# A change to a kernel

A Trainium2 kernel in raw Bass. Each change is traced through the code before it is run; then its result is given, and at the end why.

## The inputs

From the reference program:

~~~python
D_MODEL = 1024
BATCH = 1
SEQ = 1024
DEPTH = 1
DEC_BATCH = 1
DEC_SEQ = 32
PAST_LEN = 256
CHUNK = 64
A_HEADS = 8
A_DK = 128
A_DV = 128
A_WIDTH = A_HEADS * A_DK
POOL_WINDOWS = (2, 4, 8, 16)
POOL_GROUPS = 4
POOL_GDIM = 128
B_WIDTH = POOL_GROUPS * POOL_GDIM
POOL_BUF = max(POOL_WINDOWS) - 1
D_FF = 2816
PLE_DIM = 256
IN_WIDTH = 4 * A_WIDTH + B_WIDTH + 2 * D_MODEL
IN_SPLITS = (A_WIDTH, 2 * A_WIDTH, 3 * A_WIDTH, 4 * A_WIDTH,
             4 * A_WIDTH + B_WIDTH, 4 * A_WIDTH + B_WIDTH + D_MODEL)
N_NORMS = 8
EPS = 1e-6
kernel_name = 'hgrn2_pool_macaron_streaming_step'
_drawn_inputs = setup_inputs
def setup_inputs(seed: int = 0) -> dict:
    key = jax.random.key(seed)
    ks = jax.random.split(key, 24)
    def nrm(k, shape, scale):
        return jax.random.normal(k, shape, jnp.float32) * scale
    return {
        'x_prompt': nrm(ks[0], (BATCH, SEQ, D_MODEL), 1.0),
        'x_sample': nrm(ks[1], (DEC_BATCH, DEC_SEQ, D_MODEL), 1.0),
        'p_prompt': nrm(ks[2], (DEPTH, BATCH, SEQ, PLE_DIM), 1.0),
        'p_sample': nrm(ks[3], (DEPTH, DEC_BATCH, DEC_SEQ, PLE_DIM), 1.0),
        'state_hgrn': nrm(ks[4], (DEPTH, DEC_BATCH, A_HEADS, A_DK, A_DV), 0.5),
        'state_pool': nrm(ks[5], (DEPTH, DEC_BATCH, POOL_BUF, B_WIDTH), 1.0),
        'norm_gains': 1.0 + nrm(ks[6], (DEPTH, N_NORMS, D_MODEL), 0.02),
        'lb_logits': nrm(ks[7], (DEPTH + 1, A_WIDTH), 0.1),
        'w_ffn1_gu': nrm(ks[8], (DEPTH, D_MODEL, 2 * D_FF), D_MODEL ** -0.5),
        'w_ffn1_down': nrm(ks[9], (DEPTH, D_FF, D_MODEL), D_FF ** -0.5),
        'w_in': nrm(ks[10], (DEPTH, D_MODEL, IN_WIDTH), D_MODEL ** -0.5),
        'a_gnorm': 1.0 + nrm(ks[11], (DEPTH, A_DV), 0.02),
        'w_a_up': nrm(ks[12], (DEPTH, A_WIDTH, D_MODEL), A_WIDTH ** -0.5),
        'w_pool': nrm(ks[13], (DEPTH, POOL_GROUPS, POOL_GDIM, POOL_GDIM), POOL_GDIM ** -0.5),
        'pool_scale': 1.0 + nrm(ks[14], (DEPTH, B_WIDTH), 0.1),
        'w_b_up': nrm(ks[15], (DEPTH, B_WIDTH, D_MODEL), B_WIDTH ** -0.5),
        'w_out': nrm(ks[16], (DEPTH, D_MODEL, D_MODEL), D_MODEL ** -0.5),
        'w_ffn2_gu': nrm(ks[17], (DEPTH, D_MODEL, 2 * D_FF), D_MODEL ** -0.5),
        'w_ffn2_down': nrm(ks[18], (DEPTH, D_FF, D_MODEL), D_FF ** -0.5),
        'w_ple_proj': nrm(ks[19], (DEPTH, PLE_DIM, D_MODEL), PLE_DIM ** -0.5),
        'w_ple_gate': nrm(ks[20], (DEPTH, D_MODEL, D_MODEL), D_MODEL ** -0.5),
    }
def setup_inputs(seed=0):
    import zlib
    import numpy as np
    out = dict(_drawn_inputs(seed))
    spreads = {}
    factors = {}
    for name, (base, spread) in spreads.items():
        noise = np.random.default_rng([zlib.crc32(name.encode()), seed]).standard_normal(out[name].shape)
        drawn = base * np.exp(spread * noise) if base else spread * noise
        out[name] = __import__('jax').numpy.asarray(drawn.astype(out[name].dtype))
    for name, factor in factors.items():
        out[name] = (out[name] * factor).astype(out[name].dtype)
    return out
~~~

## The kernel

This version passes the check below. Parts that the changes do not touch are left out, as marked.

~~~python
from contextlib import ExitStack
import concourse.bass as bass
from concourse import mybir
ALU = mybir.AluOpType
ACT = mybir.ActivationFunctionType
F32 = mybir.dt.float32
F16 = mybir.dt.float16
BF16 = mybir.dt.bfloat16
U8 = mybir.dt.uint8
AX_X = mybir.AxisListType.X
P = 128
D_MODEL, SEQ, DEC_SEQ, D_FF = 1024, 1024, 32, 2816
HEADS, DK = 8, 128
POOL_WINDOWS, POOL_BUF = (2, 4, 8, 16), 15
PLE_DIM = 256
EPS = 1e-6
KD = D_MODEL // P
KF = D_FF // P
KP = PLE_DIM // P
T = SEQ + DEC_SEQ
G = 3
N = T // G
C = 64
NC = (T + C - 1) // C
TP = NC * C
PT = SEQ // C
WS = 32.0
UT = 4
HALF = KD // 2
STAGES = {
# ... lines 31 to 38 stand in the diff
    "ple": dict(units=10, turns=2, ks=[KD, KP] * 4, kinds="GG", banks=6),
}
ORDER = list(STAGES)
RING = max(s["units"] for s in STAGES.values())
# ... lines 43 to 52 left out
def y_tiles(name):
    s = STAGES[name]
    step = 2 if name == "ple" else 1
# ... lines 56 to 61 stand in the diff
    return q * (KD - 1) * G + sum(m2 > 0 for m2, _ in before)
def jobs_of(name, kind):
    a = len(STAGES[name]["ks"])
    if kind == "M":
        return [(t, g) for t in range(a) for g in range(G)]
    if kind == "G":
        return [(t, g) for g in range(G) for t in range(a)]
    return [(2 * q + r, g) for q in range(a // 2) for g in range(G) for r in range(2)]
class Plan:
    def __init__(self):
# ... lines 72 to 78 stand in the diff
        def norms(k):
            for _ in range(k):
# ... lines 81 to 84 left out
        before = {"ffn1_up": 3, "heads": 6, "ffn2_up": 6, "ple": 6}
        for name in ORDER:
# ... lines 87 to 90 left out
            self.load0[name] = list(loads)
            per = len(s["ks"]) * G // s["banks"]
# ... lines 93 to 106 stand in the diff
        per = len(s["ks"]) * G // r
        return pos % r, i * per + (self.base[name][pos % r] + pos // r)
# ... lines 109 to 111 left out
    def freed_by(self, name, i, u):
        s = STAGES[name]
        kind = s["kinds"][i] if isinstance(i, int) else "M" if "M" in s["kinds"] else "P"
        ends, t = [], 0
        for k in s["ks"]:
            ends.append((t // UT, (t + k - 1) // UT))
            t += k
        pos = max(n for n, (t, _) in enumerate(jobs_of(name, kind)) if ends[t][0] <= u <= ends[t][1])
        return self.job(name, i, pos)
class Tally:
    def __init__(self, sem):
        self.sem, self.base, self.n, self.loop = sem, 0, 0, None
    def inc(self, ins, k=1):
# ... lines 125 to 132 left out
        self.base = i * per + (at - first * per) if per else at
        self.n = 0
    def leave(self, trips):
        at, per = self.loop
        assert self.n == per, (str(self.sem), self.n, per)
        self.base, self.n, self.loop = at + trips * per, 0, None
# ... lines 139 to 147 left out
def build(nc, xT, pT, weights, cols, lbT, consts, masks, inv_count, state_in, pool_in,
          out_x, out_states, out_pools):
    plan = Plan()
    with ExitStack() as ctx:
        def sb(name, shape, dt):
            return ctx.enter_context(nc.sbuf_tensor(name, shape, dt))
        def sem(name):
            return ctx.enter_context(nc.semaphore(name))
        x = sb("x", [P, KD, T], F32)
        hy = sb("hy", [P, G, KD, 2 * N], F16)
        hid = sb("hid", [P, KF, G, 2 * N], F16)
        ring = sb("ring", [P, RING, 2 * UT * P], F16)
# ... lines 160 to 163 left out
        sbuf2 = sb("sbuf2", [P, 2, N], F32)
# ... lines 165 to 168 left out
        invc = sb("invc", [P, 4, 16], F32)
# ... lines 170 to 174 left out
        bank = [ctx.enter_context(nc.psum_tensor(f"bank{b}", [P, 512], F32)) for b in range(8)]
# ... lines 176 to 191 left out
        hidv = hidf.rearrange("p (s g n) -> p s g n", s=KF, g=G)
# ... lines 193 to 195 left out
        V, Q, K_, GG = arr(0), arr(1), arr(2), arr(3)
        W = [arr(4 + n) for n in range(6)]
# ... lines 198 to 203 left out
        def Sn(n):
            return S[:, n * P:(n + 1) * P]
# ... lines 206 to 214 stand in the diff
        p_split = hid[:, PL0:PL0 + 3 * KP, 0, :]
        slot_loaded = [sem(f"slot_loaded{u}") for u in range(RING)]
        unit_ready = sem("unit_ready")
        bank_full = [sem(f"bank_full{b}") for b in range(8)]
        bank_read = [sem(f"bank_read{b}") for b in range(8)]
# ... lines 220 to 239 left out
        k_ready = sem("k_ready")
# ... lines 241 to 249 left out
        head_ready = sem("head_ready")
        chain_ready = sem("chain_ready")
        state_loaded = sem("state_loaded")
# ... lines 253 to 261 stand in the diff
        vec_chain = sem("vec_chain")
        act_chain = sem("act_chain")
# ... lines 264 to 274 left out
        def _(sp):
            last = {}
            def load(name, i, u, freed, unit0=False):
                if unit0 and u == 2:
                    sp.wait_ge(x_loaded[1], 16)
# ... lines 280 to 288 stand in the diff
                for i in range(s["turns"]):
                    k = s["kinds"][i - 1] if i else None
# ... lines 291 to 294 left out
                for a, b, k in runs:
                    if b - a >= 3:
                        with sp.Fori(a, b) as i:
                            for u in range(s["units"]):
                                load(name, i, u, plan.freed_by(name, i - 1, u))
# ... lines 300 to 309 stand in the diff
                    sp.wait_ge(x_updated, 2 * (9 + g) + hf + 1)
                    sp.dma_start(out_x[:, ks, g * N:(g + 1) * N], x[:, ks, g * N:(g + 1) * N]).then_inc(x_stored, 16)
            sp.wait_ge(x_stored, 16 * 2 * G)
        @block.gpsimd
        def _(pool):
            chain = Tally(pool_chain)
            done = Tally(unit_ready)
            ws_all = wconst[:, 0:1].to_broadcast([P, UT * P])
            one_all = wconst[:, 1:2].to_broadcast([P, UT * P])
            nc.gpsimd.memset(wconst[:, 0:1], WS).then_inc(wconst_set, 1)
# ... lines 320 to 328 stand in the diff
                pool.wait_ge(pool_chain, chain.value)
                chain.inc(nc.gpsimd.tensor_tensor(hi, wtmp[:], one_all, ALU.mult))
                pool.wait_ge(pool_chain, chain.value)
                done.inc(nc.gpsimd.tensor_tensor(lo, wtmp[:], hi, ALU.subtract))
            for name in ORDER:
                s = STAGES[name]
                first = 1 if name == ORDER[0] else 0
# ... lines 336 to 351 left out
        def _(pe):
# ... lines 353 to 355 left out
            def turn(name, i, kind, rhs, ready=None, hooks=None):
# ... lines 357 to 359 left out
                for pos, (t, g) in enumerate(jobs_of(name, kind)):
                    b, uses = plan.job(name, i, pos)
                    take(b, uses)
                    for k in range(s["ks"][t]):
                        if ready:
                            ready(i, t, g, pos, k)
                        u, q = divmod(starts[t] + k, UT)
# ... lines 367 to 374 stand in the diff
                        nc.tensor.matmul(out, whi, rhs(t, k, g, 1), start=False, stop=False)
                        mm = nc.tensor.matmul(out, wlo, rhs(t, k, g, 0), start=False, stop=end)
                        if end:
                            mm.then_inc(bank_full[b], 1)
# ... lines 379 to 397 left out
            def h_wait(p):
                def ready(i, t, g, pos, k):
                    if isinstance(i, int) and i == 0 and t == 0 and k % HALF == 0:
                        pe.wait_ge(h_ready, 2 * (3 * p + g) + k // HALF + 1)
                return ready
            def up(name, p, hooks):
                for a, b, kind in turn_runs(name):
                    if a == 0:
                        turn(name, 0, kind, h_rhs, h_wait(p), hooks)
                    else:
                        with pe.Fori(a, b) as i:
                            turn(name, i, kind, h_rhs)
            def down(name, f, hooks):
                def ready(i, t, g, pos, k):
                    if isinstance(i, int) and i == 0 and pos == 0 and k == 0:
                        pe.wait_ge(hidden_ready, 66 * (f + 1))
                turn(name, 0, "M", hid_rhs(0), ready)
                for i in (1, 2):
                    turn(name, i, "M", hid_rhs(0))
                turn(name, 3, "G", hid_rhs(0), None, hooks)
            def calls(*cs):
                return [lambda c=c: norm(c) for c in cs]
# ... lines 420 to 423 left out
            def head_transposes(head, kind, src):
                for r, (j0, j1) in enumerate(TOK_TILES):
                    def fill(b, j0=j0, j1=j1):
                        for j in range(j0, j1):
                            w = min(P, TP - j * P)
                            last = nc.tensor.transpose(bank[b][0:w, (j - j0) * P:(j - j0 + 1) * P],
                                                       src[:, j * P:j * P + w], ident)
                        return last
                    piece(head, HG_FIRST[kind] + r, fill)
            def head_scores(head, kind, kk, qq):
                for r, (c0, c1) in enumerate([(0, PT), (PT, NC)]):
                    def fill(b, c0=c0, c1=c1):
                        for c in range(c0, c1):
                            h0 = C * (c % 2)
                            last = nc.tensor.matmul(bank[b][h0:h0 + C, (c - c0) // 2 * C:((c - c0) // 2 + 1) * C],
                                                    kk[:, c * C:(c + 1) * C], qq[:, c * C:(c + 1) * C],
                                                    start=True, stop=True)
                        return last
                    piece(head, HG_FIRST[kind] + r, fill)
            def head_updates(head):
                for r in range(5):
                    def fill(b, r=r):
                        for n, c in enumerate(P_CHUNKS[r]):
                            h0 = C * (c % 2)
                            j = c // 2
                            last = nc.tensor.matmul(bank[b][:, n * P:(n + 1) * P],
                                                    ktok[h0:h0 + C, j * P:(j + 1) * P],
                                                    vtok[h0:h0 + C, j * P:(j + 1) * P], start=True, stop=True)
                        return last
                    piece(head, HG_FIRST["P"] + r, fill)
# ... lines 454 to 469 left out
            def head_sumsq(head):
                pe.wait_ge(osq_ready, head * 1 + 1)
                for r in range(3):
                    c0, c1 = r * 512, min(r * 512 + 512, TP)
# ... lines 474 to 534 stand in the diff
            chain = Tally(act_chain)
            def load_x(g):
                for hf in range(2):
                    ks = slice(hf * HALF, (hf + 1) * HALF)
# ... lines 539 to 549 left out
            def step(ins):
                chain.inc(ins)
                act.wait_ge(act_chain, chain.value)
            def norm(c):
                if c >= 2:
                    what, n, g = CALLS[c - 2]
                    act.wait_ge(hfull_ready if what == "pre" else x_updated, 2 * (3 * n + g + 1))
                b, uses = plan.norm[c]
                r = rinv[:, c % 2, :]
                act.wait_ge(bank_full[b], uses + 1)
                nc.scalar.activation(r, bank[b][:, 0:N], ACT.Ln, scale=1.0 / D_MODEL, bias=eps)\
# ... lines 561 to 567 stand in the diff
                    if p == 0:
                        act.wait_ge(x_loaded[2 * g + hf], 16)
                    else:
                        act.wait_ge(x_updated, 2 * (n - 3) + hf + 1)
# ... lines 572 to 577 stand in the diff
                    act.wait_ge(hfull_ready, 2 * n + hf + 1)
                    nc.scalar.activation(hy[:, g, ks, 0:N], scratch[:, ks, :], ACT.Copy).then_inc(hhi_ready, 1)
            def up(name, f):
# ... lines 581 to 601 left out
            def evac_y(name, q, i, pos, m, g):
                b, uses = plan.job(name, i, pos)
                act.wait_ge(bank_full[b], uses + 1)
                ins = square_y(q, m, g, bank[b][:, 0:N], 1.0 / WS)
                if m:
                    ins.then_inc(ysq_ready, 1)
# ... lines 608 to 622 stand in the diff
                        evac_y(name, q, i, pos, m, g)
                seams(name, q)
            def head_job(h, kind, t, g):
                pos = jobs_of("heads", kind).index((t, g))
                b, uses = plan.job("heads", h, pos)
                act.wait_ge(bank_full[b], uses + 1)
                return b
            def gcols(a, g):
                return a[:, g * N:(g + 1) * N]
# ... lines 632 to 731 left out
            def u_copy(j, g):
                if j == 0:
                    for r in range(3):
                        wait_piece(HEADS - 1, "vT", r)
                b = head_job(HEADS, "M", j, g)
                end = min((g + 1) * N, SEQ) - g * N
                ins = nc.scalar.activation(U[j][:, UP + g * N:UP + g * N + end], bank[b][:, 0:end],
                                           ACT.Copy, scale=1.0 / WS)
                if g < G - 1:
                    ins.then_inc(bank_read[b], 1)
                    return
# ... lines 743 to 761 stand in the diff
            nc.scalar.activation(oneml[:], oneml[:], ACT.Sigmoid).then_inc(lb_ready, 1)
            up("ffn1_up", 0)
            down("ffn1_down", 0)
            act.wait_ge(pads_set, 3)
# ... lines 766 to 773 left out
                head_turn(h, True)
# ... lines 775 to 783 stand in the diff
            for n, (i, pos, m, g) in enumerate(y_tiles("ple")):
                ba, uses_a = plan.job("ple", i, pos - 1)
                b, uses = plan.job("ple", i, pos)
                if n >= 2:
                    _, pos2, m2, g2 = y_tiles("ple")[n - 2]
                    act.wait_ge(ysq_added, y_adds(3, m2, g2))
                act.wait_ge(bank_full[ba], uses_a + 1)
                nc.scalar.activation(gate_buf(n), bank[ba][:, 0:N], ACT.Sigmoid, scale=1.0 / WS)\
                    .then_inc(bank_read[ba], 1)
                act.wait_ge(bank_read[b], uses + 1)
                ins = square_y(3, m, g, hidv[:, Y0 + m, g, :])
                if m:
                    ins.then_inc(ysq_ready, 1)
# ... lines 797 to 803 stand in the diff
            def step(ins):
                chain.inc(ins)
                dve.wait_ge(vec_chain, chain.value)
            V_ = nc.vector
            dve.wait_ge(cols_loaded, 16)
            for n in (1, 5):
                step(V_.tensor_scalar(col[:, n * KD:(n + 1) * KD], col[:, n * KD:(n + 1) * KD], 0.5, None, ALU.mult))
# ... lines 811 to 817 stand in the diff
                    dve.wait_ge(squares_ready, 2 * n + hf + 1)
# ... lines 819 to 824 stand in the diff
                                                  in1=rinv[:, c % 2, :], op0=ALU.mult, op1=ALU.mult)
                    if k % HALF == HALF - 1:
                        ins.then_inc(hfull_ready, 1)
                for hf in range(2):
                    ks = slice(hf * HALF, (hf + 1) * HALF)
# ... lines 830 to 832 left out
            def add_square(q, m, g):
                if m:
                    n = y_adds(q, m, g) - 1
                    dve.wait_ge(ysq_ready, n + 1)
                    if n:
                        dve.wait_ge(ysq_added, n)
                    V_.tensor_tensor(ssq(g), ssq(g), sbuf2[:, n % 2, :], ALU.add).then_inc(ysq_added, 1)
            def post(q, c, g, y):
                dve.wait_ge(rinv_ready, c + 1)
                for hf in range(2):
                    ks = slice(hf * HALF, (hf + 1) * HALF)
                    step(V_.tensor_tensor(y[:, ks, :], y[:, ks, :],
                                          rinv[:, c % 2, :].unsqueeze(1).to_broadcast([P, HALF, N]), ALU.mult))
                    for k in range(hf * HALF, (hf + 1) * HALF):
                        ins = V_.scalar_tensor_tensor(out=xg(g, k), in0=y[:, k, :], scalar=gain(2 * q + 1, k),
# ... lines 848 to 861 stand in the diff
                per = 12
# ... lines 863 to 891 left out
            def gcols(a, g):
                return a[:, g * N:(g + 1) * N]
            def head_bank(h, kind, t, g):
                pos = jobs_of("heads", kind).index((t, g))
                return plan.job("heads", h, pos)
            def slot(h, g):
                return hidv[:, h, g, :] if isinstance(h, int) else hidv[:, bass.ds(h, 1), g, :].rearrange(
                    "p a n -> p (a n)")
# ... lines 900 to 967 left out
            def head_turn(h, with_norm, u_turn=False):
# ... lines 969 to 1003 left out
                for rs in ((0, 1), (2, 3), (4,)):
# ... lines 1005 to 1007 left out
                    for c in sorted(c for r in rs for c in P_CHUNKS[r]):
# ... lines 1009 to 1020 left out
                        if c == P_CHUNKS[r][-1]:
                            ins.then_inc(bank_read[b], 1)
                            if c < NC - 1:
                                dve.wait_ge(bank_read[b], uses + 1)
                        else:
# ... lines 1026 to 1032 stand in the diff
                    dst = chunks(W[3], C)[:, cs[0]:cs[-1] + 1:cs.step, :]
                    b, uses = evac(hh, "O", r, lambda b: V_.tensor_copy(
                        dst, b[:, 0:len(cs) * C].rearrange("p (c t) -> p c t", t=C)))
                dve.wait_ge(bank_read[b], uses + 1)
                V_.tensor_copy(mark[:, 1:2], mark[:, 0:1]).then_inc(o_ready, 1)
                for r in range(3):
                    w = min(512, TP - r * 512)
# ... lines 1040 to 1106 stand in the diff
                V_.tensor_tensor(p_split[:, :, N:2 * N], p_raw, p_split[:, :, 0:N], ALU.subtract)\
                    .then_inc(p_ready, 1)
# ... lines 1109 to 1113 left out
            V_.tensor_tensor(oneml[:], lbl[:, 1, :], lbl[:, 0, :], ALU.subtract).then_inc(lb_diff, 1)
# ... lines 1115 to 1131 left out
            with dve.Fori(2, HEADS) as h:
                chain.enter(h, 2, HEAD_STEPS + 0)
# ... lines 1134 to 1147 stand in the diff
            seams("ffn2_down", 2)
            for n, (i, pos, m, g) in enumerate(y_tiles("ple")):
                ba, uses_a = plan.job("ple", i, pos - 1)
                b, uses = plan.job("ple", i, pos)
                dve.wait_ge(bank_read[ba], uses_a + 1)
                dve.wait_ge(bank_full[b], uses + 1)
# ... lines 1154 to 1159 left out
def kernel(x_prompt, x_sample, p_prompt, p_sample, state_hgrn, state_pool, norm_gains, lb_logits,
# ... lines 1161 to 1170 left out
    stream = []
# ... lines 1172 to 1184 left out
    for h in range(HEADS):
        for base in (i0, og0, q0, f0):
# ... lines 1187 to 1199 stand in the diff
        column(wo, m)
    ffn(w_ffn2_gu[0], w_ffn2_down[0])
# ... lines 1202 to 1206 left out
    units = st.shape[0] // UT
# ... lines 1208 to 1245 left out
~~~

## The check

Each version is built for the chip and then run in the instruction-level simulator with its race detector on. The run must end, and the outputs must be finite and agree with the reference within bounds. A version can fail by a data race, a semaphore race, a deadlock, NaN or inf, wrong values, a read of memory that it has not written, or a refusal by the build. The simulator fills memory that was never written with NaN and refuses most reads of bytes that still belong to an earlier tile.

## Change 1, to the kernel above

~~~diff
--- before.py
+++ after.py
@@ -31,8 +31,8 @@
     "ffn1_up": dict(units=8, turns=11, ks=[KD] * 4, kinds="G" + "P" * 10, banks=6),
     "ffn1_down": dict(units=11, turns=4, ks=[KF] * 2, kinds="MMMG", banks=6),
     "heads": dict(units=8, turns=HEADS + 1, ks=[KD] * 4, kinds="G" + "M" * HEADS, banks=4),
-    "pool": dict(units=1, turns=1, ks=[1] * 4, kinds="M", banks=4),
-    "gates": dict(units=7, turns=8, ks=[KD, KD, KD, 4], kinds="M" * 8, banks=6),
+    "gates0": dict(units=8, turns=1, ks=[KD, KD, KD, 1, 1, 1, 1, 4], kinds="M", banks=6),
+    "gates": dict(units=7, turns=7, ks=[KD, KD, KD, 4], kinds="M" * 7, banks=6),
     "out": dict(units=8, turns=2, ks=[KD] * 4, kinds="MG", banks=6),
     "ffn2_up": dict(units=8, turns=11, ks=[KD] * 4, kinds="G" + "P" * 10, banks=6),
     "ffn2_down": dict(units=11, turns=4, ks=[KF] * 2, kinds="MMMG", banks=6),
@@ -56,6 +56,7 @@
     per = len(s["ks"]) // step
     return [(i, pos, i * per + t // step, g) for i, kind in enumerate(s["kinds"])
             for pos, (t, g) in enumerate(jobs_of(name, kind)) if t % step == step - 1]
+EARLY = {"ffn1_down": 1, "out": 2, "ffn2_down": 1}
 def y_adds(q, m, g):
     tiles = [(m2, g2) for _, _, m2, g2 in y_tiles(Y_STAGES[q])]
     before = tiles[:tiles.index((m, g)) + 1]
@@ -72,7 +73,8 @@
         uses = [0] * 8
         unit = 0
         loads = [0] * RING
-        self.base, self.unit0, self.load0 = {}, {}, {}
+        first = 0
+        self.base, self.unit0, self.load0, self.first = {}, {}, {}, {}
         self.hg_base = None
         self.norm = []
         norm_uses = iter(range(len(CALLS)))
@@ -93,14 +95,18 @@
             for b in range(s["banks"]):
                 uses[b] += per * s["turns"]
             unit += s["units"] * s["turns"]
+            self.first[name] = first
             for u in range(s["units"]):
-                loads[u] += s["turns"]
+                loads[self.slot(name, u)] += s["turns"]
+            first = (first + s["units"]) % RING
             if name == "heads":
                 self.hg_base = list(uses)
                 for b in range(4, 8):
                     uses[b] += HEADS * len(HG_PIECES) // 4
         norms(3)
         self.units = unit
+    def slot(self, name, u):
+        return (self.first[name] + u) % RING
     def job(self, name, i, pos):
         s = STAGES[name]
         r = s["banks"]
@@ -206,9 +212,8 @@
         S_IN, S_OUT = 16, 17
         U = [V, u1[:, :], Q, K_]
         UP, US = POOL_BUF, POOL_BUF + SEQ + POOL_BUF
-        hid16 = hid[:, :, :, :].rearrange("p s g n -> p (s g n)")
-        pooled = [hid16[:, 16 * T + 2 * (4 + j) * TP:16 * T + 2 * (4 + j) * TP + 2 * T].rearrange(
-            "p (g n) -> p g n", g=G) for j in range(4)]
+        pooled = [u[:, 0:T].bitcast(F16).rearrange("p (g n) -> p g n", g=G) for u in U]
+        TMP_FIRST = [W[2], W[4]]
         M0, TMP0, MIX0 = 8, 16, 18
         Y0, PL0 = 0, 8
         p_raw = hidv[:, PL0 + 3 * KP:PL0 + 6 * KP, 0, :]
@@ -253,9 +258,9 @@
         state_stored = sem("state_stored")
         pads_set = sem("pads_set")
         wconst_set = sem("wconst_set")
-        pool_loaded = sem("pool_loaded")
+        pool_loaded = [sem(f"pool_loaded{j}") for j in range(4)]
         u_ready = sem("u_ready")
-        pool_stored = sem("pool_stored")
+        pool_stored = [sem(f"pool_stored{j}") for j in range(4)]
         pooled_ready = sem("pooled_ready")
         mixed_ready = sem("mixed_ready")
         x_stored = sem("x_stored")
@@ -280,9 +285,10 @@
                 if freed is not None:
                     sp.wait_ge(bank_full[freed[0]], freed[1] + 1)
                 n = i * STAGES[name]["units"] + (plan.unit0[name] + u)
+                slot = plan.slot(name, u)
                 src = weights[n, :, :] if isinstance(n, int) else weights[
                     bass.ds(n, 1), :, :].rearrange("a p c -> p (a c)")
-                sp.dma_start(ring[:, u, :].bitcast(F32), src).then_inc(slot_loaded[u], 16)
+                sp.dma_start(ring[:, slot, :].bitcast(F32), src).then_inc(slot_loaded[slot], 16)
             for name in ORDER:
                 s = STAGES[name]
                 runs = []
@@ -300,10 +306,10 @@
                     else:
                         for i in range(a, b):
                             for u in range(s["units"]):
-                                load(name, i, u, plan.freed_by(name, i - 1, u) if i else last.get(u),
+                                load(name, i, u, plan.freed_by(name, i - 1, u) if i else last.get(plan.slot(name, u)),
                                      name == ORDER[0] and i == 0)
                 for u in range(s["units"]):
-                    last[u] = plan.freed_by(name, s["turns"] - 1, u)
+                    last[plan.slot(name, u)] = plan.freed_by(name, s["turns"] - 1, u)
             for g in range(G):
                 for hf in range(2):
                     ks = slice(hf * HALF, (hf + 1) * HALF)
@@ -320,9 +326,10 @@
             nc.gpsimd.memset(wconst[:, 1:2], 1.0).then_inc(wconst_set, 1)
             pool.wait_ge(wconst_set, 2)
             def split(name, i, u):
-                raw = ring[:, u, :].bitcast(F32)
-                hi, lo = ring[:, u, 0:UT * P], ring[:, u, UT * P:2 * UT * P]
-                pool.wait_ge(slot_loaded[u], i * 16 + 16 * (plan.load0[name][u] + 1))
+                slot = plan.slot(name, u)
+                raw = ring[:, slot, :].bitcast(F32)
+                hi, lo = ring[:, slot, 0:UT * P], ring[:, slot, UT * P:2 * UT * P]
+                pool.wait_ge(slot_loaded[slot], i * 16 + 16 * (plan.load0[name][slot] + 1))
                 if not (isinstance(i, int) and name == ORDER[0] and i == 0 and u == 0):
                     pool.wait_ge(unit_ready, done.value)
                 chain.inc(nc.gpsimd.tensor_tensor(wtmp[:], raw, ws_all, ALU.mult))
@@ -367,8 +374,9 @@
                         if u not in seen:
                             seen.add(u)
                             pe.wait_ge(unit_ready, i * s["units"] + (plan.unit0[name] + u + 1))
-                        whi = ring[:, u, q * P:(q + 1) * P]
-                        wlo = ring[:, u, (UT + q) * P:(UT + q + 1) * P]
+                        slot = plan.slot(name, u)
+                        whi = ring[:, slot, q * P:(q + 1) * P]
+                        wlo = ring[:, slot, (UT + q) * P:(UT + q + 1) * P]
                         out = bank[b][:, 0:N]
                         end = k == s["ks"][t] - 1
                         nc.tensor.matmul(out, whi, rhs(t, k, g, 0), start=(k == 0), stop=False)
@@ -474,61 +482,59 @@
                     def fill(b, c0=c0, c1=c1):
                         return nc.tensor.matmul(bank[b][:, 0:c1 - c0], ones, W[4][:, c0:c1], start=True, stop=True)
                     piece(head, HG_FIRST["SS"] + r, fill)
-            def v_there(head):
-                for g in range(G):
-                    pos = jobs_of("heads", "M").index((0, g)) if not (isinstance(head, int) and head == 0) \
-                        else jobs_of("heads", "G").index((0, g))
-                    b, uses = plan.job("heads", head, pos)
-                    pe.wait_ge(bank_read[b], uses + 1)
             def operands(head, n):
                 pe.wait_ge(operand_ready, head * 8 + n)
             def head_hooks(h):
                 hh = h - 1
                 return {
-                    (3, None): [lambda: operands(hh, 1), lambda: head_transposes(hh, "kT", W[3])],
-                    (4, None): [lambda: operands(hh, 3), lambda: head_scores(hh, "L32", W[0], W[0])],
-                    (5, None): [lambda: operands(hh, 5), lambda: head_scores(hh, "L16", W[1], W[1]),
+                    (0, 3): [lambda: pe.wait_ge(k_ready, h), lambda: head_transposes(hh, "vT", V)],
+                    (4, None): [lambda: operands(hh, 1), lambda: head_transposes(hh, "kT", W[3])],
+                    (5, None): [lambda: operands(hh, 3), lambda: head_scores(hh, "L32", W[0], W[0])],
+                    (6, None): [lambda: operands(hh, 5), lambda: head_scores(hh, "L16", W[1], W[1]),
                                 lambda: operands(hh, 7), lambda: head_scores(hh, "D16", W[4], W[2])],
-                    (6, None): [lambda: head_updates(hh)],
-                    (8, None): [lambda: operands(hh, 8), lambda: head_outputs(hh)],
-                    (10, None): [lambda: head_sumsq(hh)],
+                    (7, None): [lambda: head_updates(hh)],
+                    (9, None): [lambda: operands(hh, 8), lambda: head_outputs(hh)],
+                    (11, None): [lambda: head_sumsq(hh)],
                 }
             pe.wait_ge(ones_loaded, 16)
             norm(0)
-            up("ffn1_up", 0, {(0, 3): calls(1), (1, 3): calls(2)})
-            down("ffn1_down", 0, {(2, 10): calls(3), (3, 16): calls(4), (4, 12): calls(5), (5, 16): calls(6)})
-            turn("heads", 0, "G", h_rhs, h_wait(1), {(0, 6): calls(7), (3, 6): calls(8)})
+            up("ffn1_up", 0, {(1, 2): calls(1), (4, 3): calls(2)})
+            down("ffn1_down", 0, {(2, 5): calls(3), (3, 9): calls(4), (4, 5): calls(5), (5, 9): calls(6)})
+            turn("heads", 0, "G", h_rhs, h_wait(1), {(0, 5): calls(7), (3, 6): calls(8)})
             with pe.Fori(1, HEADS + 1) as h:
-                for g in range(G):
-                    b, uses = plan.job("heads", h - 1, 0)
-                pe.wait_ge(k_ready, h)
-                head_transposes(h - 1, "vT", V)
                 turn("heads", h, "M", h_rhs, None, head_hooks(h))
-            def pooled_rhs(t, k, g, w):
-                return pooled[t][:, g, w * N:(w + 1) * N]
-            turn("pool", 0, "M", pooled_rhs, lambda i, t, g, pos, k: pe.wait_ge(pooled_ready, t + 1) if g == 0 else None)
             def gate_rhs(t, k, g, w):
                 if t < 2:
                     return hyp(g, k, w)
                 return hid[:, (0 if t == 2 else MIX0) + k, g, w * N:(w + 1) * N]
-            pe.wait_ge(head_ready, HEADS)
-            pe.wait_ge(mixed_ready, 12)
-            with pe.Fori(0, 8) as i:
+            def first_gate_rhs(t, k, g, w):
+                if 3 <= t < 7:
+                    return pooled[t - 3][:, g, w * N:(w + 1) * N]
+                return gate_rhs(min(t, 3), k, g, w)
+            def first_gate_ready(i, t, g, pos, k):
+                if t == 2 and g == 0 and k in (0, KD - 1):
+                    pe.wait_ge(head_ready, HEADS if k else HEADS - 1)
+                if 3 <= t < 7 and g == 0:
+                    pe.wait_ge(pooled_ready, t - 2)
+                if t == 7 and g == 0 and k == 0:
+                    pe.wait_ge(mixed_ready, 12)
+            turn("gates0", 0, "M", first_gate_rhs, first_gate_ready)
+            with pe.Fori(0, KD - 1) as i:
                 turn("gates", i, "M", gate_rhs)
             pe.wait_ge(mixed_ready, 12 + 24)
             turn("out", 0, "M", hid_rhs(M0))
             turn("out", 1, "G", hid_rhs(M0), None,
-                 {(5, 6): calls(9), (8, 6): calls(10), (9, 6): calls(11)})
-            up("ffn2_up", 2, {(1, 6): calls(12), (2, 6): calls(13), (5, 6): calls(14)})
-            down("ffn2_down", 1, {(2, 10): calls(15), (3, 16): calls(16), (4, 12): calls(17), (5, 16): calls(18)})
+                 {(4, 5): calls(9), (7, 6): calls(10), (9, 5): calls(11)})
+            up("ffn2_up", 2, {(1, 2): calls(12), (3, 3): calls(13), (6, 5): calls(14)})
+            down("ffn2_down", 1, {(2, 5): calls(15), (3, 9): calls(16), (4, 5): calls(17), (5, 9): calls(18)})
             def ple_rhs(t, k, g, w):
                 return hyp(g, k, w) if t % 2 == 0 else p_split[:, G * k + g, w * N:(w + 1) * N]
             def ple_ready(i, t, g, pos, k):
                 h_wait(3)(i, t, g, pos, k)
                 if i == 0 and t == 1 and g == 0 and k == 0:
                     pe.wait_ge(p_ready, 1)
-            turn("ple", 0, "G", ple_rhs, ple_ready, {(0, 6): calls(19), (4, 6): calls(20)})
-            turn("ple", 1, "G", ple_rhs, None, {(10, 3): calls(21), (18, 3): calls(22)})
+            turn("ple", 0, "G", ple_rhs, ple_ready, {(0, 5): calls(19), (6, 1): calls(20)})
+            turn("ple", 1, "G", ple_rhs, None, {(8, 5): calls(21), (16, 5): calls(22)})
             norm(23)
         @block.scalar
         def _(act):
@@ -561,7 +567,7 @@
                     .then_inc(bank_read[b], 1)
                 act.wait_ge(bank_read[b], uses + 1)
                 nc.scalar.activation(r, r, ACT.Exp, scale=-0.5).then_inc(rinv_ready, 1)
-            def pre(p, c, g):
+            def pre(p, c, g, between=None):
                 n = 3 * p + g
                 for hf in range(2):
                     ks = slice(hf * HALF, (hf + 1) * HALF)
@@ -572,6 +578,8 @@
                     if n:
                         act.wait_ge(h_ready, 2 * (n - 1) + hf + 1)
                     nc.scalar.activation(scratch[:, ks, :], xg(g)[:, ks, :], ACT.Square).then_inc(squares_ready, 1)
+                if between:
+                    between()
                 norm(c)
                 for hf in range(2):
                     ks = slice(hf * HALF, (hf + 1) * HALF)
@@ -608,15 +616,20 @@
                 nc.scalar.activation(yv[:, g, m, :], bank[b][:, 0:N], ACT.Copy, scale=1.0 / WS)\
                     .then_inc(bank_read[b], 1)
             def seams(name, q):
+                last = [[t for t in y_tiles(name) if t[0] == STAGES[name]["turns"] - 1 and t[3] == g]
+                        for g in range(G)] + [[]]
+                early = EARLY[name]
+                def evac(tiles):
+                    for i, pos, m, g in tiles:
+                        evac_y(name, q, i, pos, m, g)
+                evac(last[0][:early])
                 for g in range(G):
-                    for i, pos, m, gg in y_tiles(name):
-                        if i == STAGES[name]["turns"] - 1 and gg == g:
-                            evac_y(name, q, i, pos, m, g)
+                    evac(last[g][early:])
                     if q == 2 and g == 0:
                         act.dma_start(p_raw, pT).then_inc(p_loaded, 16)
                     c = 3 + 6 * q + 2 * g
                     norm(c)
-                    pre(q + 1, c + 1, g)
+                    pre(q + 1, c + 1, g, lambda: evac(last[g + 1][:early]))
             def down(name, q):
                 for i, pos, m, g in y_tiles(name):
                     if i < STAGES[name]["turns"] - 1:
@@ -743,19 +756,24 @@
                 nc.scalar.activation(U[j][:, US:US + DEC_SEQ], bank[b][:, end:N], ACT.Copy, scale=1.0 / WS)\
                     .then_inc(bank_read[b], 1)
                 act.wait_ge(bank_read[b], plan.job("heads", HEADS, jobs_of("heads", "M").index((j, g)))[1] + 1)
-                act.dma_start(U[j][:, US - POOL_BUF:US], pool_in[:, j, :]).then_inc(pool_loaded, 16)
-                act.dma_start(out_pools[0, j], U[j][:, UP + SEQ - POOL_BUF:UP + SEQ]).then_inc(pool_stored, 16)
+                act.dma_start(U[j][:, US - POOL_BUF:US], pool_in[:, j, :]).then_inc(pool_loaded[j], 16)
+                act.dma_start(out_pools[0, j], U[j][:, UP + SEQ - POOL_BUF:UP + SEQ]).then_inc(pool_stored[j], 16)
                 act.dma_start(out_pools[1, j], U[j][:, US + DEC_SEQ - POOL_BUF:US + DEC_SEQ])\
-                    .then_inc(pool_stored, 16)
+                    .then_inc(pool_stored[j], 16)
+            def gate(name, i, t, g, dst):
+                b, uses = plan.job(name, i, 3 * t + g)
+                act.wait_ge(bank_full[b], uses + 1)
+                nc.scalar.activation(dst, bank[b][:, 0:N], ACT.Sigmoid, scale=1.0 / WS).then_inc(bank_read[b], 1)
             def gates():
-                with act.Fori(0, 8) as i:
+                for t in range(2):
+                    for g in range(G):
+                        gate("gates0", 0, t, g, gcols(TMP_FIRST[t], g))
+                with act.Fori(0, KD - 1) as i:
                     for t in range(2):
                         for g in range(G):
-                            b, uses = plan.job("gates", i, 3 * t + g)
-                            act.wait_ge(mixed_ready, i * 3 + (12 - 3 + g + 1))
-                            act.wait_ge(bank_full[b], uses + 1)
-                            nc.scalar.activation(hidv[:, TMP0 + t, g, :], bank[b][:, 0:N], ACT.Sigmoid,
-                                                 scale=1.0 / WS).then_inc(bank_read[b], 1)
+                            if t == 0 and g == 0:
+                                act.wait_ge(mixed_ready, i * 3 + (12 + 3))
+                            gate("gates", i, t, g, hidv[:, TMP0 + t, g, :])
             for g in range(G):
                 pre(0, g, g)
             act.wait_ge(lb_diff, 1)
@@ -775,9 +793,8 @@
             chain.leave(HEADS - 2)
             head_turn(HEADS, True, True)
             onorm(HEADS - 1)
-            act.wait_ge(mixed_ready, 12)
+            gates()
             act.wait_ge(state_stored, 32 * HEADS)
-            gates()
             down("out", 1)
             up("ffn2_up", 1)
             down("ffn2_down", 2)
@@ -797,7 +814,6 @@
                 if m == KD - 1:
                     norm(21 + g)
             act.wait_ge(state_stored, 32 * HEADS)
-            act.wait_ge(pool_stored, 32 * 4)
         @block.vector
         def _(dve):
             chain = Tally(vec_chain)
@@ -811,7 +827,7 @@
             V_.tensor_scalar(col[:, 8 * KD + 1:8 * KD + 5], col[:, 8 * KD + 1:8 * KD + 5], 1.0 / WS, None, ALU.mult)\
                 .then_inc(cols_ready, 1)
             dve.wait_ge(cols_ready, 1)
-            def pre(p, c, g):
+            def pre(p, c, g, between=None):
                 n = 3 * p + g
                 for hf in range(2):
                     ks = slice(hf * HALF, (hf + 1) * HALF)
@@ -819,6 +835,8 @@
                     step(V_.tensor_reduce(half_sum[:] if hf else ssq(g), scratch[:, ks, :].rearrange("p k n -> p n k"),
                                           AX_X, ALU.add))
                 V_.tensor_tensor(ssq(g), ssq(g), half_sum[:], ALU.add).then_inc(sums_ready, 1)
+                if between:
+                    between()
                 dve.wait_ge(rinv_ready, c + 1)
                 for k in range(KD):
                     ins = V_.scalar_tensor_tensor(out=scratch[:, k, :], in0=xg(g, k), scalar=gain(2 * p, k),
@@ -848,14 +866,21 @@
                                                       in1=xg(g, k), op0=ALU.mult, op1=ALU.add)
                     ins.then_inc(x_updated, 1)
             def seams(name, q):
-                for i, _, m, g in y_tiles(name):
-                    add_square(q, m, g)
-                    if m < KD - 1:
-                        continue
+                tiles = y_tiles(name)
+                last = [[t for t in tiles if t[0] == STAGES[name]["turns"] - 1 and t[3] == g]
+                        for g in range(G)] + [[]]
+                early = EARLY[name]
+                def add(ts):
+                    for _, _, m, g in ts:
+                        add_square(q, m, g)
+                add([t for t in tiles if t[0] < STAGES[name]["turns"] - 1])
+                add(last[0][:early])
+                for g in range(G):
+                    add(last[g][early:])
                     c = 3 + 6 * q + 2 * g
                     post(q, c, g, yv[:, g, :, :])
                     dve.wait_ge(x_updated, 2 * (3 * q + g + 1))
-                    pre(q + 1, c + 1, g)
+                    pre(q + 1, c + 1, g, lambda: add(last[g + 1][:early]))
                     if q == 2 and g == 0:
                         split_p()
             def up(name, f):
@@ -1026,7 +1051,10 @@
                             step(ins)
                 dve.wait_ge(bank_read[b], uses + 1)
                 V_.tensor_copy(mark[:, 1:2], mark[:, 0:1]).then_inc(chain_ready, 1)
-                if not u_turn:
+                if u_turn:
+                    pooling(0)
+                    pooling(1)
+                else:
                     for g in range(G):
                         silu_q(h, "M", g, g + 4)
                 for r, cs in enumerate(O_CHUNKS):
@@ -1040,67 +1068,81 @@
                     b, uses = evac(hh, "SS", r, lambda b: V_.tensor_copy(W[1][:, r * 512:r * 512 + w], b[:, 0:w]))
                 dve.wait_ge(bank_read[b], uses + 1)
                 V_.tensor_copy(mark[:, 1:2], mark[:, 0:1]).then_inc(ss_ready, 1)
-                if not u_turn:
+                if u_turn:
+                    pooling(2)
+                else:
                     decay_keys(h)
             HEAD_STEPS = 3 + 1 + 12
-            def pooling():
-                dve.wait_ge(pool_loaded, 64)
-                for j, w in enumerate(POOL_WINDOWS):
-                    for g in range(G):
-                        b, uses = head_bank(HEADS, "M", j, g)
-                        dve.wait_ge(bank_read[b], uses + 1)
-                    src, n, bufs = U[j], 1, [W[4], W[5]]
-                    end = US + DEC_SEQ
-                    k = 0
-                    while n < w:
-                        dst = bufs[k % 2]
-                        step(V_.tensor_tensor(dst[:, 2 * n - 1:end], src[:, 2 * n - 1:end],
-                                              src[:, n - 1:end - n], ALU.add))
-                        src, n, k = dst, 2 * n, k + 1
-                    t = bufs[k % 2]
-                    step(V_.tensor_tensor(t[:, 0:POOL_BUF], src[:, UP:UP + POOL_BUF], invc[:, j, 0:POOL_BUF], ALU.mult))
-                    step(V_.tensor_tensor(t[:, 0:POOL_BUF], t[:, 0:POOL_BUF], U[j][:, UP:UP + POOL_BUF], ALU.subtract))
-                    step(V_.scalar_tensor_tensor(out=t[:, POOL_BUF:SEQ], in0=src[:, UP + POOL_BUF:UP + SEQ],
-                                                 scalar=1.0 / w, in1=U[j][:, UP + POOL_BUF:UP + SEQ],
-                                                 op0=ALU.mult, op1=ALU.subtract))
-                    step(V_.scalar_tensor_tensor(out=t[:, SEQ:T], in0=src[:, US:US + DEC_SEQ], scalar=1.0 / w,
-                                                 in1=U[j][:, US:US + DEC_SEQ], op0=ALU.mult, op1=ALU.subtract))
-                    tg = t[:, 0:T].rearrange("p (g n) -> p g n", g=G)
-                    step(V_.tensor_copy(pooled[j][:, :, 0:N], tg))
-                    V_.tensor_tensor(pooled[j][:, :, N:2 * N], tg, pooled[j][:, :, 0:N], ALU.subtract)\
-                        .then_inc(pooled_ready, 1)
-                    dve.wait_ge(pooled_ready, j + 1)
+            def pooling(j):
+                w = POOL_WINDOWS[j]
+                for g in range(G):
+                    b, uses = head_bank(HEADS, "M", j, g)
+                    dve.wait_ge(bank_read[b], uses + 1)
+                dve.wait_ge(pool_loaded[j], 16)
+                step(V_.memset(U[j][:, 0:POOL_BUF], 0.0))
+                src, n, bufs = U[j], 1, [W[0], GG]
+                end = US + DEC_SEQ
+                k = 0
+                while n < w:
+                    dst = bufs[k % 2]
+                    step(V_.tensor_tensor(dst[:, 2 * n - 1:end], src[:, 2 * n - 1:end],
+                                          src[:, n - 1:end - n], ALU.add))
+                    src, n, k = dst, 2 * n, k + 1
+                t = bufs[k % 2]
+                step(V_.tensor_tensor(t[:, 0:POOL_BUF], src[:, UP:UP + POOL_BUF], invc[:, j, 0:POOL_BUF], ALU.mult))
+                step(V_.tensor_tensor(t[:, 0:POOL_BUF], t[:, 0:POOL_BUF], U[j][:, UP:UP + POOL_BUF], ALU.subtract))
+                step(V_.scalar_tensor_tensor(out=t[:, POOL_BUF:SEQ], in0=src[:, UP + POOL_BUF:UP + SEQ],
+                                             scalar=1.0 / w, in1=U[j][:, UP + POOL_BUF:UP + SEQ],
+                                             op0=ALU.mult, op1=ALU.subtract))
+                step(V_.scalar_tensor_tensor(out=t[:, SEQ:T], in0=src[:, US:US + DEC_SEQ], scalar=1.0 / w,
+                                             in1=U[j][:, US:US + DEC_SEQ], op0=ALU.mult, op1=ALU.subtract))
+                dve.wait_ge(pool_stored[j], 32)
+                tg = t[:, 0:T].rearrange("p (g n) -> p g n", g=G)
+                step(V_.tensor_copy(pooled[j][:, :, 0:N], tg))
+                V_.tensor_tensor(pooled[j][:, :, N:2 * N], tg, pooled[j][:, :, 0:N], ALU.subtract)\
+                    .then_inc(pooled_ready, 1)
             def mixed():
-                for pos, (t, g) in enumerate(jobs_of("pool", "M")):
-                    b, uses = plan.job("pool", 0, pos)
-                    s = sbuf2[:, pos % 2, :]
+                for n, (t, g) in enumerate((t, g) for t in range(4) for g in range(G)):
+                    b, uses = plan.job("gates0", 0, 3 * (3 + t) + g)
+                    s = sbuf2[:, n % 2, :]
                     dst = hid[:, MIX0 + t, g, :]
                     dve.wait_ge(bank_full[b], uses + 1)
                     V_.tensor_scalar(s, bank[b][:, 0:N], pscale(t), None, ALU.mult).then_inc(bank_read[b], 1)
                     dve.wait_ge(bank_read[b], uses + 1)
                     step(V_.tensor_copy(dst[:, 0:N], s))
                     V_.tensor_tensor(dst[:, N:2 * N], s, dst[:, 0:N], ALU.subtract).then_inc(mixed_ready, 1)
-                    dve.wait_ge(mixed_ready, pos + 1)
+                    dve.wait_ge(mixed_ready, n + 1)
+            def gated(name, i, t, g, pos, s):
+                bs, uses_s = plan.job(name, i, 3 * (t - 2) + g)
+                b, uses = plan.job(name, i, pos)
+                dve.wait_ge(bank_read[bs], uses_s + 1)
+                dve.wait_ge(bank_full[b], uses + 1)
+                V_.scalar_tensor_tensor(out=s, in0=bank[b][:, 0:N], scalar=1.0 / WS, in1=s,
+                                        op0=ALU.mult, op1=ALU.mult).then_inc(bank_read[b], 1)
+                return lambda: dve.wait_ge(bank_read[b], uses + 1)
+            def join(a, s, dst):
+                step(V_.tensor_tensor(a, a, s, ALU.add))
+                step(V_.tensor_scalar(dst[:, 0:N], a, 1.0, None, ALU.mult))
+                V_.tensor_tensor(dst[:, N:2 * N], a, dst[:, 0:N], ALU.subtract).then_inc(mixed_ready, 1)
             def gates():
-                with dve.Fori(0, 8) as i:
+                ta, tb = TMP_FIRST
+                for g in range(G):
+                    gated("gates0", 0, 2, g, 6 + g, gcols(ta, g))
+                mixed()
+                for g in range(G):
+                    gated("gates0", 0, 3, g, 21 + g, gcols(tb, g))()
+                    join(gcols(ta, g), gcols(tb, g), hid[:, M0, g, :])
+                with dve.Fori(0, KD - 1) as i:
                     chain.enter(i, 0, 6)
                     for t in (2, 3):
                         for g in range(G):
-                            bs, uses_s = plan.job("gates", i, 3 * (t - 2) + g)
-                            b, uses = plan.job("gates", i, 3 * t + g)
                             s = hidv[:, TMP0 + t - 2, g, :]
-                            dve.wait_ge(bank_read[bs], uses_s + 1)
-                            dve.wait_ge(bank_full[b], uses + 1)
-                            V_.scalar_tensor_tensor(out=s, in0=bank[b][:, 0:N], scalar=1.0 / WS, in1=s,
-                                                    op0=ALU.mult, op1=ALU.mult).then_inc(bank_read[b], 1)
+                            there = gated("gates", i, t, g, 3 * t + g, s)
                             if t == 3:
-                                a = hidv[:, TMP0, g, :]
-                                dst = hid[:, bass.ds(i + M0, 1), g, :].rearrange("p a n -> p (a n)")
-                                dve.wait_ge(bank_read[b], uses + 1)
-                                step(V_.tensor_tensor(a, a, s, ALU.add))
-                                step(V_.tensor_scalar(dst[:, 0:N], a, 1.0, None, ALU.mult))
-                                V_.tensor_tensor(dst[:, N:2 * N], a, dst[:, 0:N], ALU.subtract).then_inc(mixed_ready, 1)
-                chain.leave(8)
+                                there()
+                                join(hidv[:, TMP0, g, :], s, hid[:, bass.ds(i + (M0 + 1), 1), g, :].rearrange(
+                                    "p a n -> p (a n)"))
+                chain.leave(KD - 1)
             def split_p():
                 dve.wait_ge(p_loaded, 16)
                 step(V_.tensor_copy(p_split[:, :, 0:N], p_raw))
@@ -1134,14 +1176,8 @@
                 head_turn(h, True)
             chain.leave(HEADS - 2)
             head_turn(HEADS, True, True)
-            for j in range(4):
-                ins = V_.memset(U[j][:, 0:POOL_BUF], 0.0)
-            ins.then_inc(pads_set, 1)
-            dve.wait_ge(pads_set, 4)
             onorm(HEADS - 1)
-            pooling()
-            mixed()
-            dve.wait_ge(pool_stored, 32 * 4)
+            pooling(3)
             gates()
             seams("out", 1)
             up("ffn2_up", 1)
@@ -1187,13 +1223,14 @@
             column(win, base + h)
     for j in range(4):
         column(win, up0 + j)
-    for j in range(4):
-        stream.append(np.asarray(w_pool)[0, j][None])
     wa, wb = tiles(w_a_up[0]), tiles(w_b_up[0])
     for m in range(KD):
         column(win, ga0 + m)
         column(win, gb0 + m)
         column(wa, m)
+        if m == 0:
+            for j in range(4):
+                stream.append(np.asarray(w_pool)[0, j][None])
         column(wb, m)
     wo = tiles(w_out[0])
     for m in range(KD):
~~~

### Trace

1. Hunks in order.
- STAGES: "pool" is replaced by "gates0" (8 units, ks 8,8,8,1,1,1,1,4, 6 banks), and "gates" has 7 turns.
- EARLY is added.
- Plan gains `first` and `slot()`, a rotating ring index; SP, GpSimd and PE index `ring` and `slot_loaded` through it.
- `pooled` moves onto U, and TMP_FIRST is W[2], W[4].
- `pool_loaded` and `pool_stored` become one semaphore per j.
- PE: `v_there` goes, the vT transposes become a hook, all norm hooks move, and a first gate turn is added.
- ScalarE and VectorE: `pre` takes `between`, `seams` is reordered, and gates0 work is added.
- VectorE: `pooling(j)` is spread through the last head turn, with W[0] and GG as temporaries; `mixed`, `gated` and `join` are rewritten.
- The weight stream puts the pool weights after `column(wa, 0)`.

2. Stream against ks. For m=0 the stream holds ga 8, gb 8, wa 8, four pool tiles and wb 4, which is 32 tiles or 8 units. Tiles t=3..6 start at 24..27, all in unit 6, and t=7 starts at 28, unit 7. That matches. Later columns hold 28 tiles, 7 units.

3. Ring slots, RING = 11. `first` is 0 for ffn1_up, then 8, 8 (heads), 5 (gates0), 2 (gates), 9 (out), 6 (ffn2_up), 3 (ffn2_down), 3 (ple). Can a load land on a slot still in use? Heads fills slots 8,9,10,0..4; gates0 fills 5..10,0,1. Its slot 5 was last used by ffn1_down, and `last.get(plan.slot(name, u))` returns that user's bank_full. The split waits `load0[name][slot] + 1` loads of that same slot, and `loads` is incremented through `slot()`. A reload follows the matmul that followed the split of the old load, so two loads of a slot never share the semaphore in flight. Ring accounting agrees.

4. gates0 banks. There are 24 jobs over 6 banks, 4 uses each. Positions 0..5 are read by ScalarE, 6..8 by `gated` t=2, 9..20 by `mixed`, 21..23 by `gated` t=3. Position 12 needs position 6 read, and VectorE does that before `mixed`. PE at t=7 waits for `mixed_ready` 12, all of which come from positions 9..20. No circle here.

5. Storage. `hid` has 1056 fp32 per slot and the old pooled address puts W[j] at 8T+(4+j)TP. V spans 8448..9536 and slot M0=8 spans 8448..9504. Does `join` of the first gate overwrite pooled[0] while PE reads it? It waits bank_full of positions 21..23, after all pool matmuls, and the skill page on TensorE states that matmuls complete in program order. W[4] (17152..18240) overlaps TMP0 slots 16 and 17, but ScalarE waits `i * 3 + (12 + 3)`, so the first joins have finished. Closed.

6. Pooled over U. `dve.wait_ge(pool_stored[j], 32)` precedes the copy, so both stores have read U[j]; `pool_loaded[j]` precedes the sums. Whether onorm still reads GG, W[2] or W[4] depends on omitted lines; nothing is concluded from those.

7. Seams with `between`, ffn1_down. The last turn has positions 0..5, g = pos//2. ScalarE evacuates position 2 between the squares and norm(4); PE's norm(4) hook sits in position 3, after position 2. VectorE increments sums_ready before its own `between`. The square order follows `y_tiles`, so the `ysq_added` numbers hold. For "out", positions 4 and 5 are evacuated before norm(10), whose hook is in position 7. Both orders can proceed.

8. Meaning of hook keys. Keys such as (18, 3) and (3, 16) fit only (position, k): ple has 24 positions, and k reaches 21 in ffn_down. `turn` calls `take(b, uses)` before the k loop, so a hook at (6, k) lies behind the take of position 6.

9. Early norm hooks in ffn1_up: norm(1) at (1, 2), norm(2) at (4, 3). ScalarE runs all three `pre(0, g, g)` before `up`, so no job bank is read until norm(2). Positions 0..4 use banks 0..4, free of this stage's earlier jobs. Progress holds.

10. Heads: norm(8) is at (3, 6) with 4 banks. Position 3 is the last one without reuse, so this also holds.

11. ffn2_up: norm(12) at (1, 2), norm(13) at (3, 3), norm(14) now at (6, 5), formerly (5, 6). With 6 banks, `pos % r` gives position 6 bank 0, use one higher than position 0. Therefore PE at position 6 must have bank_read[0] from ffn2_up position 0 first. Body of `take` is left out, but its arguments are that bank and use, and no other printed line protects the overwritten result.

12. Who reads ffn2_up position 0? ScalarE reaches `up("ffn2_up", 1)` only after `down("out", 1)`. The seams at q=1, g=2 have c = 3+6+4 = 13 and then `pre(2, 14, 2, ...)`. Its `norm(14)` waits `bank_full[b]` of the norm's own use. For g=2 `between` evacuates `last[3]`, an empty list, so it reads no ffn2_up bank. VectorE likewise reaches its `up` after `seams("out", 1)`, where `pre` waits `rinv_ready, c + 1` = 15, which ScalarE has not given.

13. The circle: PE position 6 waits for the read of bank 0; both possible readers sit in the seam before `up`; the seam waits for norm(14); norm(14) is issued by PE only at k=5 of position 6. Could the norm bank be filled otherwise? Only the PE hook issues `norm(14)`. The old key (5, 6) lay before the first reuse; the new key lies behind it. GpSimd and SP can only prefetch weights and read no PSUM bank.

14. ple has the same shape: norm(20) at (6, 1) instead of (4, 6), 6 banks, and the evacuation of its position 0 follows `seams("ffn2_down", 2)`, whose last call is norm(20). It would block too if reached. The turn-1 hooks (8, 5) and (16, 5) have t=0 and k below 8, so they do fire.

15. Ranking. The circle at ffn2_up position 6 arises on every schedule. Races through GG or W[2] rest on lines not printed and stay mere possibilities. The forecast is a hang, with PE waiting on bank_read[0] and ScalarE and VectorE waiting for norm 14.

Verdict before the run: it deadlocks (chance of passing: 7 in 100).

### Result

The version deadlocked.

~~~text
DeadlockException: Deadlock detected!
simulate(): machine quiescent with 55 timeline(s) still parked — deadlock:
  core 0 I-10318: parked on SemWait { wait: SyncWait { sync_type: semaphore, id: 118, ant_name: Some("bank_full6"), wait_mode: sem_ge_imm, wait_value: Some(56), wait_reg: None }, receive_overhead_ns: 8 }
  core 0 I-12213: parked on SemWait { wait: SyncWait { sync_type: semaphore, id: 144, ant_name: Some("rinv_ready"), wait_mode: sem_ge_imm, wait_value: Some(15), wait_reg: None }, receive_overhead_ns: 7 }
[cut]
~~~

## Trying a fix

Steps 11 to 13 found it: `rinv_ready` 15 is VectorE's wait `c + 1` for c = 14, and `bank_full6` 56 is likely ScalarE's wait in norm(14); the rest is cut. Both hooks must precede position 6, so (6, 5) and step 14's (6, 1) move back.

~~~diff
--- before.py
+++ after.py
@@ -526,5 +526,5 @@
             turn("out", 1, "G", hid_rhs(M0), None,
                  {(4, 5): calls(9), (7, 6): calls(10), (9, 5): calls(11)})
-            up("ffn2_up", 2, {(1, 2): calls(12), (3, 3): calls(13), (6, 5): calls(14)})
+            up("ffn2_up", 2, {(1, 2): calls(12), (3, 3): calls(13), (5, 5): calls(14)})
             down("ffn2_down", 1, {(2, 5): calls(15), (3, 9): calls(16), (4, 5): calls(17), (5, 9): calls(18)})
             def ple_rhs(t, k, g, w):
@@ -534,5 +534,5 @@
                 if i == 0 and t == 1 and g == 0 and k == 0:
                     pe.wait_ge(p_ready, 1)
-            turn("ple", 0, "G", ple_rhs, ple_ready, {(0, 5): calls(19), (6, 1): calls(20)})
+            turn("ple", 0, "G", ple_rhs, ple_ready, {(0, 5): calls(19), (4, 6): calls(20)})
             turn("ple", 1, "G", ple_rhs, None, {(8, 5): calls(21), (16, 5): calls(22)})
             norm(23)
~~~

Position 5 of ffn2_up and position 4 of ple use banks 5 and 4, whose previous tiles are evacuated before norm(13) and norm(19), so PE reaches both hooks without a read from the next stage. No count or address changes, and the norm order stays. The other norm hooks check out by the same test. The remaining risk is a fault in the part after ffn2_up that the hang hid. Chance of passing: 88 in 100.

The patched version passed the check.

The run confirms that nothing else stops this kernel in the simulator once both hooks precede position 6; the patched version was not run on a chip. The patch cures the fault without added waits. It gives up the later places of the two hooks: norm 14 stands one k before its old place, and norm 20 returns to its old key. The "ple" hunk was not tested alone; the code is its only support.

## Why change 1 failed

The rule comes from the code: a hook on which the reader of a bank depends has to precede the reuse of that bank. Before the change the keys `(5, 6): calls(14)` and `(4, 6): calls(20)` kept to it, since both stood ahead of position 6, the first to take again a bank that the same 6-bank stage has filled. A chip would hang as well, because the waits themselves form the circle.

The trace in hindsight. Steps 11 to 13 decided it. Step 1 is false in "all norm hooks move": `calls(8)` stays at `(3, 6)`. It is also too broad on pooling: `pooling(0)`, `pooling(1)` and `pooling(2)` stand in the last head turn, but `pooling(3)` follows it, after `onorm(HEADS - 1)`. Of the two names it gives for PE, only `ring` is indexed through `slot()`; PE waits on `unit_ready`, not on `slot_loaded`. Step 11 rested on the left-out body of `take`; the parked norm wait and the passing run support that reading. The failing run did not get as far as step 14's second circle; the patched version removes it with `(4, 6): calls(20)`. Step 15's doubt about GG and W[2], and the left-out onorm lines of step 6, raise no complaint in the patched version, which keeps those lines.

To carry over. When a hook moves to a later position, list the takes of reused banks that it now stands behind, those of banks that the previous stage filled included, and check for each whether the read it waits for comes only after a wait, direct or through another engine, for what the hook issues.
